# A change to a kernel

A Trainium2 kernel in raw Bass. Each change is traced through the code before it is run; then its result is given, and at the end why.

## The inputs

From the reference program:

~~~python
D_MODEL = 1024
BATCH = 1
SEQ = 256
DEPTH = 1
DEC_BATCH = 8
DEC_SEQ = 8
PAST_LEN = 2048
PAGE_SIZE = 128
D_CONF = D_MODEL
CONF_KERNEL = 31
D_SSM = D_MODEL
SSM_HEAD_DIM = 64
SSM_HEADS = D_SSM // SSM_HEAD_DIM
SSM_GROUPS = 2
SSM_HPG = SSM_HEADS // SSM_GROUPS
SSM_STATE = 128
SSM_CONV = 4
SSD_CHUNK = 128
XBC_DIM = D_SSM + 2 * SSM_GROUPS * SSM_STATE
D_MIX = D_CONF + D_SSM
IN_COLS = 2 * D_CONF + D_SSM + XBC_DIM + SSM_HEADS
MOE_GROUPS = 4
EXPERTS_PER_GROUP = 8
N_EXPERTS = MOE_GROUPS * EXPERTS_PER_GROUP
TOP_K_INNER = 2
D_EXPERT = D_MODEL // 2
EPS = 1e-6
kernel_name = 'hymba_conformer_ssd_hmoe_step'
~~~

The reference program's inputs, by name, type and shape:

~~~text
x_prompt: float32 [1, 256, 1024]
x_sample: float32 [8, 8, 1024]
state_conf_conv: float32 [1, 8, 30, 1024]
state_ssm_conv: float32 [1, 8, 3, 1536]
state_ssm: float32 [1, 8, 16, 64, 128]
ln_mix: float32 [1, 1024]
w_in: float32 [1, 1024, 4624]
conf_dw_w: float32 [1, 31, 1024]
conf_dw_b: float32 [1, 1024]
conf_ln_g: float32 [1, 1024]
conf_ln_b: float32 [1, 1024]
ssm_conv_w: float32 [1, 4, 1536]
ssm_conv_b: float32 [1, 1536]
ssm_dt_bias: float32 [1, 16]
ssm_a_log: float32 [1, 16]
ssm_d: float32 [1, 16]
ssm_norm_g: float32 [1, 1024]
w_out: float32 [1, 2048, 1024]
ln_ffn: float32 [1, 1024]
router_group_w: float32 [1, 1024, 4]
router_group_b: float32 [1, 4]
router_expert_w: float32 [1, 4, 1024, 8]
router_expert_b: float32 [1, 4, 8]
expert_w_gate: float32 [1, 32, 1024, 512]
expert_w_up: float32 [1, 32, 1024, 512]
expert_w_down: float32 [1, 32, 512, 1024]
ln_final: float32 [1024]
~~~

## The kernel

This version passes the check below. Parts that the changes do not touch are left out, as marked.

~~~python
from contextlib import ExitStack
import concourse.bass as bass
from concourse import mybir
ALU = mybir.AluOpType
ACT = mybir.ActivationFunctionType
AX = mybir.AxisListType
F32 = mybir.dt.float32
I32 = mybir.dt.int32
P = 128
D = 1024
KD = D // P
TP = 256
NB, TB = 8, 8
TS = NB * TB
T = TP + TS
TILES = [(0, 128), (128, 128), (256, 64)]
NC = D // P
KW = 31
HIST = KW - 1
SW = 4
SH = SW - 1
H, HD, NS, G = 16, 64, 128, 2
XBC = D + 2 * G * NS
XC_N = XBC // P
C_UA, C_UB, C_Z, C_X, C_DT = 0, D, 2 * D, 3 * D, 3 * D + XBC
SEQ_W = HIST + TB
U_W = HIST + TP + NB * SEQ_W
XSEQ_W = SH + TB
X_W = SH + TP + NB * XSEQ_W
EPS = 1e-6
NE, EG, NG = 32, 8, 4
# ... lines 32 to 37 stand in the diff
UNITS = ["ub0", "ua0", "ub1", "ua1", "x0", "x1", "x2", "z0", "z1", "o0", "o1", "o2", "o3"]
N_MIX = len(UNITS)
# ... lines 40 to 49 stand in the diff
        if c == 0:
            jobs += [(("dtT",), "act")]
        if c == 1:
            jobs += [(("ut", q), "act") for q in range(2)] + [(("us", q), "act") for q in range(2)]
    for c in range(NC):
        jobs += [(("in", "z", c), "act")]
        if c == 1:
            jobs += [(("xtail", q), "act") for q in range(3)] + [(("xs", q), "act") for q in range(3)]
    jobs += [(("mean",), "dve"), (("var",), "act")]
    for r in range(3):
        jobs += [(("xT", r, q), "dve") for q in range(2)] + [(("bT", r), "dve")]
        jobs += [(("acum", r), "dve"), (("cb", r), "dve")]
        jobs += [(("seg", r, q), "dve") for q in range(4)]
# ... lines 63 to 83 left out
JOBS = bank_jobs()
J = {name: n for n, (name, _) in enumerate(JOBS)}
# ... lines 86 to 89 left out
def build(nc, A, O):
    hn_dram = nc.dram_tensor("hn_scratch", (T, D), F32).ap()
    ye_dram = nc.dram_tensor("ye_scratch", (T * 4, D // 2), F32).ap()
    with ExitStack() as ctx:
# ... lines 94 to 96 left out
        def S(name):
            if name not in sems:
                sems[name] = ctx.enter_context(nc.semaphore("s_" + name))
            return sems[name]
        bank = [ctx.enter_context(nc.psum_tensor(f"bank{i}", [P, 512], F32)) for i in range(8)]
        ring = sb("ring", [P, R, UNIT])
        xt = sb("xt", [P, 3, D])
# ... lines 104 to 107 left out
        vv = sb("vv", [P, NC, T])
        xc = sb("xc", [P, XC_N, T])
# ... lines 110 to 112 left out
        ident = sb("ident", [P, P])
        tri = sb("tri", [P, P])
        later = sb("later", [P, P])
        before = sb("before", [P, P])
# ... lines 117 to 120 left out
        par = sb("par", [P, NC, N_PAR])
        spar = sb("spar", [P, XC_N, SW + 1])
        lnmix = sb("lnmix", [P, KD])
        lnffn = sb("lnffn", [P, KD])
        dtb = sb("dtb", [P, H])
        alog = sb("alog", [P, H])
        dsk = sb("dsk", [P, NC])
        xs = sb("xs", [P, XC_N, TS])
# ... lines 129 to 136 left out
        u_seq = u[:, :, HIST + TP:].rearrange("p c (b w) -> p c b w", b=NB)
        ht = ra[:, NC * U_W:].rearrange("p (k t) -> p k t", k=KD)
        xb = rb[:, :].rearrange("p (c t) -> p c t", c=XC_N)
        xb_seq = xb[:, :, SH + TP:].rearrange("p c (b w) -> p c b w", b=NB)
        pst, sst, sstate = yf[0:N_PAR, 0:D], zf[0:SW + 1, 0:XBC], vf[0:NB * SH, 0:XBC]
        cstate = [xcf[0:4 * HIST, D * h:D * h + D] for h in range(2)]
        sig = [yf[:, D + T * b:D + T * b + T] for b in range(2)]
        uac = [yf[:, D + 2 * T + T * b:D + 2 * T + T * b + T] for b in range(1)]
        usc = vv[:, :, TP:T]
        tmp = xtf[:, 0:XC_N * TS]
# ... lines 147 to 159 left out
        hp = ra[:, 3072:4096].rearrange("p (c n) -> p c n", c=NC)
        hpt = ra[:, 4096:5120].rearrange("p (c n) -> p c n", c=NC)
        h0t = [hp, hpt]
        h0 = [ra[:, 5120:6144], ra[:, 6144:7168], xtf[:, D:2 * D], xtf[:, 2 * D:3 * D]]
        h0 = [v.rearrange("p (b n) -> p b n", b=NB) for v in h0]
# ... lines 165 to 205 left out
        def bc(ap, shape):
            return ap.to_broadcast(shape)
        def wait(eng, sem, value):
            if isinstance(value, int) and value <= 0:
                return
            eng.wait_ge(sem, value)
        def wait_apart(eng, sem, value):
            eng.wait_ge(S("ident"), 1)
            eng.wait_ge(sem, value)
        filled = S("filled")
        free = {"act": S("act_read"), "dve": S("dve_read")}
        def take(pe, *name):
            n = J[name]
            if n >= 8:
                pe.wait_ge(free[JOBS[n - 8][1]], RANK[n - 8] + 1)
            return bank[n % 8]
        def got(eng, *name):
            eng.wait_ge(filled, J[name] + 1)
            return bank[J[name] % 8]
# ... lines 225 to 227 left out
        def after_read(eng, *name):
            eng.wait_ge(*read_of(name))
        ring_in = [S(f"ring_in{s}") for s in range(R)]
        def landed(eng, unit):
            n = UNITS.index(unit)
            eng.wait_ge(ring_in[n % R], 16 * (n // R + 1))
            return ring[:, n % R, :]
        slot_pre = [len([n for n in range(N_MIX) if n % R == s]) for s in range(R)]
        u_slot = [(N_MIX + m) % R for m in range(R)]
        ctx.enter_context(nc.allow_non_contiguous_dma(reason="small parameters and state rows"))
        block = ctx.enter_context(nc.Block())
        w_in = A["w_in"][0].rearrange("(p k) c -> p k c", k=KD)
        w_out = A["w_out"][0].rearrange("(c p) n -> p c n", p=P)
        def expert_src(m, e):
            w = [A["expert_w_gate"], A["expert_w_up"], A["expert_w_down"]][m % 3]
            v = w[0, bass.ds(e, 1)].rearrange("e a b -> (e a) b")
# ... lines 244 to 252 stand in the diff
            col = {"ub": C_UB, "ua": C_UA, "x": C_X, "z": C_Z}
            def slot_free(n):
                if n >= R:
                    old = UNITS[n - R]
                    if old == "o3":
                        sp_.wait_ge(filled, J[("outs",)] + 1)
                    elif old[0] == "o":
                        sp_.wait_ge(S("wo_used"), int(old[1]) + 1)
                    else:
                        sp_.wait_ge(filled, J[last[old]] + 1)
            for n, unit in enumerate(UNITS):
                slot_free(n)
                kind, i = unit[:-1], int(unit[-1])
                if kind == "o":
                    dst, src = ring[:, n % R, :].rearrange("p (c n) -> p c n", c=4), w_out[:, 4 * i:4 * i + 4, :]
                else:
# ... lines 269 to 277 stand in the diff
                    sp_.wait_ge(S("gu_done") if m % 3 < 2 else S("dn_done"), 2 * i + b - 1)
                    sp_.dma_start(ring[:, u_slot[m], :], expert_src(m, 2 * i + b)).then_inc(ring_in[u_slot[m]], 16)
            sp_.wait_ge(S("count_ready"), 1)
            over = sp_.value_load(mcount[0:1, 0:1], min_val=0, max_val=T)
            with sp_.If(over > CAP):
                sp_.wait_ge(S("dn_done"), NE)
                with sp_.Fori(0, MAXPASS - 1) as q:
                    with sp_.Fori(0, NE) as e:
                        sp_.wait_ge(S("sl_next"), q * NE + e + 1)
                        for m in range(3):
                            sp_.dma_start(ring[:, m, :], expert_src(m, e)).then_inc(S("sl_w"), 16)
            sp_.wait_ge(S("ye_all"), 1)
            sp_.wait_ge(S("dn_done"), NE)
            ye_tok = ye_dram.rearrange("(t c) n -> t (c n)", c=4)
            for r, (t0, n) in enumerate(TILES):
                sp_.dma_start(ring[0:n, r, 0:2 * D], ye_tok[t0:t0 + n, :]).then_inc(S("ye_in"), 16)
            for r, (t0, n) in enumerate(TILES):
                sp_.wait_ge(S("y_final"), r + 1)
# ... lines 296 to 301 stand in the diff
            def link(ins):
                own[0] += 1
                ins.then_inc(S("pool_own"), 1)
                pool.wait_ge(S("pool_own"), own[0])
# ... lines 306 to 308 left out
            for m in (ident, before, later):
# ... lines 310 to 312 left out
            pool.memset(u[:, :, 0:HIST], 0.0)
            link(pool.memset(xb[:, :, 0:SH], 0.0))
            sel = lambda o, pat, op, fill, base, cm: pool.affine_select(
                out=o, in_=o, compare_op=op, fill=fill, base=base, pattern=pat, channel_multiplier=cm)
            sel(ident[:, :], [[-1, P]], ALU.not_equal, 1.0, 0, 1).then_inc(S("ident"), 1)
# ... lines 318 to 322 left out
            for m in (trib, laterb):
                v = m[:, :].rearrange("p (b i) -> p b i", b=NB)
                link(sel(v, [[-TB, NB], [0, TB]], ALU.is_ge, 0.0, 0, 1))
                link(sel(v, [[TB, NB], [0, TB]], ALU.is_ge, 0.0, TB - 1, -1))
            for half in range(2):
                v = bmask[32 * half:32 * half + 32, :]
                link(sel(v, [[-TB, 4]], ALU.is_ge, 0.0, 0, 1))
                link(sel(v, [[TB, 4]], ALU.is_ge, 0.0, TB - 1, -1))
            pool.memset(dtk[:, :, :], 0.0).then_inc(S("consts"), 1)
            for c in range(NC):
                b = c % 2
                after_read(pool, "in", "a", c)
                pool.tensor_tensor(u[:, c, HIST:HIST + TP], uac[b][:, 0:TP], sig[b][:, 0:TP], ALU.mult)
                link(pool.tensor_tensor(usc[:, c, :], uac[b][:, TP:T], sig[b][:, TP:T], ALU.mult))
                pool.tensor_copy(u_seq[:, c, :, HIST:], usc[:, c, :].rearrange("p (b t) -> p b t", b=NB))\
# ... lines 338 to 400 stand in the diff
            for g in range(NG):
                pool.dma_start(wr[:, :, NG + EG * g:NG + EG * g + EG],
                               A["router_expert_w"][0, g].rearrange("(p k) n -> p k n", k=KD))\
                    .then_inc(S("wr_in"), 16)
            pool.dma_start(rbias[:, 0:NG], A["router_group_b"].to_broadcast([P, NG])).then_inc(S("wr_in"), 16)
            pool.dma_start(rbias[:, NG:], A["router_expert_b"].rearrange("a g e -> a (g e)").to_broadcast([P, NE]))\
                .then_inc(S("wr_in"), 16)
            pool.wait_ge(S("y_done"), 1)
            pool.iota(slotno[:, :].rearrange("p (a s) -> p a s", a=2), [[0, 2], [1, CAP]], base=0,
                      channel_multiplier=0, allow_small_or_imprecise_dtypes=True)
            pool.iota(desc4, [[-1, NG]], base=NG, channel_multiplier=0, allow_small_or_imprecise_dtypes=True)
            pool.iota(desc8, [[-1, EG]], base=EG, channel_multiplier=0, allow_small_or_imprecise_dtypes=True)
            pool.iota(tokid, [[P, 3]], base=0, channel_multiplier=1, allow_small_or_imprecise_dtypes=True)
            link(pool.memset(halfrow, 2 * BIG))
            link(pool.memset(halfrow[CAP:P, :], 2 * BIG + 1))
# ... lines 416 to 421 left out
            def carry_wait(w):
                pool.tensor_tensor(wait_word[:, w:w + 1], halfrow, halfrow, ALU.add)
# ... lines 424 to 427 left out
            def scatter_dma(b, sem):
                pool.indirect_dma_start(ye_dram[:, :], bass.IndirectOffsetOnAxis(ap=scur[b][:, 0:1], axis=0),
                                        yo[b], None, bounds_check=4 * T - 1, oob_is_err=False)\
                    .then_inc(sem, 16)
# ... lines 432 to 455 left out
            with pool.If(over > CAP):
                pool.memset(gat[0], 0.0).then_inc(S("sl_next"), 1)
                with pool.Fori(0, MAXPASS - 1) as q:
                    pool.wait_ge(S("sl_idx"), q + 1)
                    carry_wait(2)
                    with pool.Fori(0, NE) as e:
# ... lines 462 to 469 left out
                        pool.wait_ge(S("sl_y"), n + 1)
                        carry_wait(4)
                        scatter_dma(0, S("sl_sc"))
                        pool.wait_ge(S("sl_sc"), 16 * (n + 1))
# ... lines 474 to 482 stand in the diff
            for r, (t0, n) in enumerate(TILES):
                pe.wait_ge(S("xn"), r + 1)
                for q in range(2):
# ... lines 486 to 510 stand in the diff
                pt = take(pe, *name)
                if unit is None:
                    w, m = wdt, H
                else:
                    w, m = landed(pe, unit).rearrange("p (k c) -> p k c", k=KD)[:, :, P * c:P * c + P], P
                for k in range(KD):
                    ins = pe.matmul(pt[0:m, 0:T], w[:, k, :], ht[:, k, :], start=k == 0, stop=k == KD - 1)
# ... lines 518 to 523 stand in the diff
            for c in range(XC_N):
                project(("in", "x", c), f"x{c // 4}", c % 4)
                if c == 0:
                    after_read(pe, "in", "dt", 0)
                    pt = take(pe, "dtT")
                    for r, (t0, n) in enumerate(TILES):
                        ins = pe.transpose(pt[0:n, H * r:H * r + H], dtr[:, t0:t0 + n], ident[0:H, 0:H])
                    ins.then_inc(filled, 1)
                if c == 1:
                    pe.wait_ge(S("glu"), NC)
                    for q in range(2):
                        pt = take(pe, "ut", q)
                        for k in range(4):
                            ins = pe.transpose(pt[0:HIST, P * k:P * k + P], u[:, 4 * q + k, TP:TP + HIST],
                                               ident[:, :])
                        ins.then_inc(filled, 1)
                    for q in range(2):
                        pt = take(pe, "us", q)
                        for k in range(4):
                            ins = pe.transpose(pt[0:TS, P * k:P * k + P], usc[:, 4 * q + k, :], ident[:, :])
                        ins.then_inc(filled, 1)
            for c in range(NC):
                project(("in", "z", c), f"z{c // 4}", c % 4)
                if c == 1:
                    after_read(pe, "in", "x", XC_N - 1)
                    for q in range(3):
                        pt = take(pe, "xtail", q)
                        for k in range(4):
                            ins = pe.transpose(pt[0:SH, P * k:P * k + P], xb[:, 4 * q + k, TP:TP + SH], ident[:, :])
                        ins.then_inc(filled, 1)
                    for q in range(3):
                        pt = take(pe, "xs", q)
                        for k in range(4):
# ... lines 557 to 563 stand in the diff
            ins.then_inc(filled, 1)
            pe.wait_ge(S("vsq"), 1)
            pt = take(pe, "var")
            for c in range(NC):
                ins = pe.matmul(pt[:, 0:T], ones[:, :], yt[:, c, :], start=c == 0, stop=c == NC - 1)
            ins.then_inc(filled, 1)
            pe.wait_ge(S("xact"), 1)
            for r, (t0, n) in enumerate(TILES):
                m_tri, m_later = (tri, later) if r < 2 else (trib, laterb)
                tt = toks(r)
                for q in range(2):
                    pt = take(pe, "xT", r, q)
                    for k in range(4):
                        ins = pe.transpose(pt[0:n, P * k:P * k + P], xc[:, 4 * q + k, tt], ident[:, :])
# ... lines 578 to 642 left out
            pt = take(pe, "yds")
            for k in range(NC):
                for hh in range(2):
                    hd = 2 * k + hh
                    ins = pe.matmul(pt[64 * hh:64 * hh + 64, TS * k:TS * k + TS],
                                    xdt[0:TS, 2, HD * hd:HD * hd + HD], segs[:, hd, :], start=True, stop=True)
            ins.then_inc(filled, 1)
            pe.wait_ge(S("xw"), 3)
# ... lines 651 to 657 stand in the diff
                        ins = pe.transpose(pt[:, P * k:P * k + P], h0[c % 4][:, 4 * q + k, :], ident[:, :])
                    ins.then_inc(filled, 1)
                for q in range(2):
                    pt = take(pe, "sts", c, q)
# ... lines 662 to 665 left out
                after_read(pe, "h0T", c, 1)
                pt = take(pe, "yos", c)
                for b in range(NB):
                    ins = pe.matmul(pt[:, TB * b:TB * b + TB], h0t[c % 2][:, b, :],
                                    xc[:, NC + G + g, TP + TB * b:TP + TB * b + TB], start=True, stop=True)
# ... lines 671 to 729 left out
            slot_values(take(pe, "slots")).then_inc(filled, 1)
            after_read(pe, "slots")
            pe.wait_ge(free["act"], len([1 for _, who in JOBS if who == "act"]))
# ... lines 733 to 781 left out
            with pe.If(over > CAP):
                pe.wait_ge(S("xgt"), NE + 1)
                pe.wait_ge(S("yo"), NE)
                with pe.Fori(0, MAXPASS - 1) as q:
# ... lines 786 to 788 left out
                    with pe.Fori(0, NE) as e:
# ... lines 790 to 795 left out
                        gate_up(0, ring[:, 0, :], ring[:, 1, :]).then_inc(S("sl_gu"), 1)
                        wait_apart(pe, S("sl_hid"), n + 1)
                        hidden_T(0).then_inc(S("sl_hT"), 1)
                        pe.wait_ge(S("sl_hidt"), n + 1)
# ... lines 800 to 830 stand in the diff
            pt = got(act, "spar")
            act.activation(spar[:, :, :].rearrange("p c r -> p (c r)"), pt[:, 0:60], ACT.Copy)
            act.wait_ge(S("consts"), 1)
            for c in range(XC_N):
                ins = act.activation(xb_seq[:, c, :, 0:SH],
                                     pt[:, 60 + 24 * c:84 + 24 * c].rearrange("p (b t) -> p b t", b=NB), ACT.Copy)
            ins.then_inc(free["act"], 1)
            for h in range(2):
                for q in range(2):
                    pt = got(act, "cst", h, q)
                    for c in range(4):
                        ins = act.activation(u_seq[:, 4 * q + c, 4 * h:4 * h + 4, 0:HIST],
                                             pt[:, 120 * c:120 * c + 120].rearrange("p (b t) -> p b t", b=4), ACT.Copy)
                    ins.then_inc(free["act"], 1)
# ... lines 845 to 854 stand in the diff
            act.wait_ge(S("glu"), NC)
            act.activation(dtr, pt[0:H, 0:T], ACT.Copy).then_inc(free["act"], 1)
            def rows_out(dst, pt, q):
                act.activation(dst[:, 512 * q:512 * q + 512], pt[0:dst.shape[0], :], ACT.Copy)\
                    .then_inc(free["act"], 1)
            for c in range(XC_N):
                pt = got(act, "in", "x", c)
                act.activation(xb[:, c, SH:SH + TP], pt[:, 0:TP], ACT.Copy)
                act.activation(xs[:, c, :], pt[:, TP:T], ACT.Copy).then_inc(free["act"], 1)
                if c == 0:
                    pt = got(act, "dtT")
                    for r in range(3):
                        n = TILES[r][1]
                        ins = act.activation(dtk[0:n, r, :], pt[0:n, H * r:H * r + H], ACT.Copy)
                    ins.then_inc(free["act"], 1)
                if c == 1:
# ... lines 871 to 875 left out
                    act.dma_start(O["new_conf_conv_prompt"][0, 0], ut_rows).then_inc(S("u_out"), 16)
                    for b in range(NB):
                        act.dma_start(O["new_conf_conv_sample"][0, b, HIST - TB:HIST, :],
                                      us_rows[TB * b:TB * b + TB, :]).then_inc(S("u_out"), 16)
            for c in range(NC):
                pt = got(act, "in", "z", c)
                act.activation(zz[:, c, :], pt[:, 0:T], ACT.Silu).then_inc(free["act"], 1)
                if c == 1:
# ... lines 884 to 888 left out
                    act.dma_start(O["new_ssm_conv_prompt"][0, 0], xtail_rows).then_inc(S("x_out"), 16)
                    for t in range(SH):
                        act.dma_start(O["new_ssm_conv_sample"][0, :, t, :], xs_rows[TB - SH + t:TS:TB, :])\
                            .then_inc(S("x_out"), 16)
            act.wait_ge(S("xconv"), XC_N)
            act.wait_ge(S("xconv_s"), 1)
# ... lines 895 to 902 left out
            act.wait_ge(S("x_out"), 16 * (1 + SH))
            act.activation(yt[:, :, :], vv[:, :, :], ACT.Square).then_inc(S("vsq"), 1)
            pt = got(act, "var")
            act.activation(yt[:, 0, :], pt[:, 0:T], ACT.Sqrt, scale=1.0 / D, bias=ssq[:, 7:8]).then_inc(free["act"], 1)
# ... lines 907 to 911 left out
            for r, (t0, n) in enumerate(TILES):
# ... lines 913 to 915 left out
                act.activation(dte[0:n, :], na[0:n, H:2 * H], ACT.Exp, scale=-1.0).then_inc(S("dte"), 1)
# ... lines 917 to 921 left out
                if r == 1:
                    for q in range(2):
                        pt = got(act, "eb", r, q)
                        act.activation(eb[:, 4 * q:4 * q + 4, :], pt[:, :].rearrange("p (c i) -> p c i", c=4), ACT.Exp)\
                            .then_inc(free["act"], 1)
                    for q in range(2):
                        pt = got(act, "hpT", q)
                        act.activation(hpt[:, 4 * q:4 * q + 4, :], pt[:, :].rearrange("p (c i) -> p c i", c=4),
                                       ACT.Copy).then_inc(free["act"], 1)
                if r == 2:
                    act.wait_ge(S("hp_done"), 1)
                    pt = got(act, "eb", r, 0)
                    act.activation(ebs, pt[:, :].rearrange("p (c i) -> p c i", c=NC), ACT.Exp)\
                        .then_inc(free["act"], 1)
            act.wait_ge(S("hp_out"), 16)
            for c in range(NC):
                if c >= 2:
                    act.wait_ge(filled, J[("yos", c - 2)] + 1)
                for q in range(2):
                    pt = got(act, "h0T", c, q)
                    act.activation(h0t[c % 2][:, 4 * q:4 * q + 4, :], pt[:, :].rearrange("p (b n) -> p b n", b=4),
                                   ACT.Copy).then_inc(free["act"], 1)
            act.wait_ge(S("gated"), 1)
            act.activation(sq, yt[:, :, :], ACT.Square).then_inc(S("ysq"), 1)
            for g, name in enumerate(("rms", "rms1")):
                pt = got(act, name)
                act.activation(rs[:, g, :], pt[:, 0:T], ACT.Sqrt, scale=1.0 / (D // G), bias=ssq[:, 7:8])\
                    .then_inc(free["act"], 1)
# ... lines 950 to 957 left out
            act.dma_start(gfin, A["ln_final"].rearrange("(a d) -> a d", a=1).to_broadcast([P, D])).then_inc(S("gfin_in"), 16)
            for r, (t0, n) in enumerate(TILES):
                act.wait_ge(S("hn"), r + 1)
                act.dma_start(hn_dram[t0:t0 + n, :], hn[0:n, r, :]).then_inc(S("hn_out"), 16)
# ... lines 962 to 990 left out
            act.wait_ge(S("keep_out"), 16)
            act.wait_ge(S("u_out"), 16 * (1 + NB))
        @block.vector
        def _(dve):
            own = [0]
            def link(ins):
                own[0] += 1
                ins.then_inc(S("dve_own"), 1)
                dve.wait_ge(S("dve_own"), own[0])
            tt_ = lambda out, a, b, op: dve.tensor_tensor(out, a, b, op)
            stt = lambda out, a, s_, b, op0, op1: dve.scalar_tensor_tensor(out=out, in0=a, scalar=s_, in1=b,
                                                                           op0=op0, op1=op1)
            dve.wait_ge(S("rt"), 1)
            link(dve.reciprocal(rst[:, 3:6], rst[:, 0:3]))
# ... lines 1005 to 1011 stand in the diff
                    v = pt[:, :].rearrange("p (k t) -> p k t", k=4)[:, :, 0:n]
                    tt_(ht[:, 4 * q:4 * q + 4, toks(r)], v,
                        bc(lnmix[:, 4 * q:4 * q + 4].unsqueeze(2), [P, 4, n]), ALU.mult).then_inc(free["dve"], 1)
            def conv(src, dst, w, bias_row, taps, chunks, ready, sem, step):
                n = 0
                for c0 in range(0, chunks, 2):
                    ready(c0 + 1)
                    for k in range(taps):
                        for c in (c0, c0 + 1):
                            v, o = src[:, c, k:k + TP], dst[:, c, 0:TP]
                            if k == 0:
                                ins = dve.tensor_scalar(o, v, w[:, c, 0:1], w[:, c, bias_row:bias_row + 1],
                                                        ALU.mult, ALU.add)
                            else:
                                dve.wait_ge(step, n if k == taps - 1 and c > c0 else n - 1)
                                ins = stt(o, v, w[:, c, k:k + 1], o, ALU.mult, ALU.add)
                            if k < taps - 1:
                                ins.then_inc(step, 1)
                                n += 1
                            else:
                                ins.then_inc(sem, 1)
            after_read(dve, "par")
            conv(u, vv, par, R_DWB, KW, NC, lambda c: dve.wait_ge(S("glu"), c + 1), S("conv"), S("tap"))
            after_read(dve, "dtT")
            dve.wait_ge(S("ssm_in"), 16 * 5)
            dve.wait_ge(S("consts"), 1)
            link(tt_(dtk[:, :, :], dtk[:, :, :], bc(dtb[:, :].unsqueeze(1), [P, 3, H]), ALU.add))
            d48 = dtk[:, :, :].rearrange("p r h -> p (r h)")
# ... lines 1040 to 1045 stand in the diff
            link(tt_(sp[:, 1, :], sp[:, 1, :], sp[:, 2, :], ALU.mult))
            link(tt_(sp[:, 2, :], sp[:, 1, :], sp[:, 1, :], ALU.mult))
            link(dve.tensor_scalar(sp[:, 3, :], sp[:, 2, :], 1.0 / 17, None, ALU.mult))
            for k in (15, 13, 11, 9, 7, 5, 3):
                link(stt(sp[:, 3, :], sp[:, 3, :], 1.0 / k, sp[:, 2, :], ALU.add, ALU.mult))
            link(stt(sp[:, 3, :], sp[:, 3, :], 1.0, sp[:, 1, :], ALU.add, ALU.mult))
            link(dve.tensor_scalar(sp[:, 4, :], d48, 0.0, None, ALU.max))
            link(stt(d48, sp[:, 3, :], 2.0, sp[:, 4, :], ALU.mult, ALU.add))
            stt(dta[:, :, :], dtk[:, :, :], -1.0, bc(alog[:, :].unsqueeze(1), [P, 3, H]), ALU.mult, ALU.mult)\
                .then_inc(S("dta"), 1)
            pt = got(dve, "mean")
            stt(vv[:, :, :], bc(pt[:, 0:T].unsqueeze(1), [P, NC, T]), -1.0 / D, vv[:, :, :], ALU.mult, ALU.add)\
                .then_inc(free["dve"], 1)
            after_read(dve, "mean")
            dve.sem_inc(S("v_mean"), 1)
            after_read(dve, "var")
            link(dve.reciprocal(yt[:, 0, :], yt[:, 0, :]))
            tt_(vv[:, :, :], vv[:, :, :], bc(yt[:, 0:1, :], [P, NC, T]), ALU.mult).then_inc(S("v_norm"), 1)
            dve.wait_ge(S("v_norm"), 1)
            dve.wait_ge(S("x_out"), 16 * (1 + SH))
            for r, (t0, n) in enumerate(TILES):
                sg, m_tri = (seg, tri) if r < 2 else (segs, trib)
                for q in range(2):
                    pt = got(dve, "xT", r, q)
                    tt_(xdt[0:n, r, 512 * q:512 * q + 512].rearrange("p (h c) -> p h c", h=8),
                        pt[0:n, :].rearrange("p (h c) -> p h c", h=8),
                        bc(dtk[0:n, r, 8 * q:8 * q + 8].unsqueeze(2), [n, 8, HD]), ALU.mult).then_inc(free["dve"], 1)
                pt = got(dve, "bT", r)
                dve.tensor_copy(bt[0:n, r, :], pt[0:n, 0:G * NS]).then_inc(free["dve"], 1)
                pt = got(dve, "acum", r)
                dve.tensor_scalar(na[0:n, :], pt[0:n, 0:2 * H], -1.0, None, ALU.mult).then_inc(free["dve"], 1)
                pt = got(dve, "cb", r)
                tt_(cbm[0:n, :, 0:n], pt[0:n, 0:2 * P].rearrange("p (g i) -> p g i", g=G)[:, :, 0:n],
                    bc(m_tri[0:n, 0:n].unsqueeze(1), [n, G, n]), ALU.mult).then_inc(free["dve"], 1)
                after_read(dve, "cb", r)
                for q in range(4):
# ... lines 1082 to 1086 left out
                    ins.then_inc(free["dve"], 1)
                dve.wait_ge(S("dte"), r + 1)
                if r > 0:
                    dve.wait_ge(filled, J[("st", r - 1, 1)] + 1)
                tt_(xw[0:n, :].rearrange("p (h c) -> p h c", h=H), xdt[0:n, r, :].rearrange("p (h c) -> p h c", h=H),
                    bc(dte[0:n, :].unsqueeze(2), [n, H, HD]), ALU.mult).then_inc(S("xw"), 1)
# ... lines 1093 to 1098 left out
                if r == 1:
                    after_read(dve, "eb", 1, 1)
                    for q in range(2):
                        pt = got(dve, "yo", q)
                        tt_(yt[:, 4 * q:4 * q + 4, toks(r)], c4(pt), eb[:, 4 * q:4 * q + 4, :], ALU.mult)\
                            .then_inc(free["dve"], 1)
                    after_read(dve, "yo", 1)
                if r < 2:
                    for q in range(2):
# ... lines 1108 to 1110 left out
                        ins.then_inc(free["dve"], 1)
                    for q in range(2):
# ... lines 1113 to 1120 left out
                        ins.then_inc(free["dve"], 1)
                    if r == 1:
                        after_read(dve, "st", 1, 1)
                        dve.sem_inc(S("hp_done"), 1)
            dve.wait_ge(filled, J[("yd", 1, 1)] + 1)
# ... lines 1126 to 1128 left out
            dve.tensor_copy(yt[:, :, TP:T], pt[:, :].rearrange("p (c i) -> p c i", c=NC)).then_inc(free["dve"], 1)
            after_read(dve, "yds")
            after_read(dve, "eb", 2, 0)
            for c in range(NC):
                for q in range(2):
# ... lines 1134 to 1139 left out
                    ins.then_inc(free["dve"], 1)
                after_read(dve, "sts", c, 1)
                dve.sem_inc(S("h0_new"), 1)
# ... lines 1143 to 1145 left out
                tt_(ebs[:, c, :], ebs[:, c, :], pt[:, 0:TS], ALU.mult).then_inc(free["dve"], 1)
# ... lines 1147 to 1160 left out
            dve.wait_ge(S("x_again"), 48)
            for r in range(2):
                for q in range(2):
                    pt = got(dve, "out", r, q)
                    v = xt[:, r, 512 * q:512 * q + 512]
                    tt_(v, v, pt[:, :], ALU.add).then_inc(free["dve"], 1)
                after_read(dve, "out", r, 1)
                dve.sem_inc(S("x2"), 1)
# ... lines 1169 to 1172 left out
            ins.then_inc(free["dve"], 1)
            after_read(dve, "outs")
            dve.sem_inc(S("x2"), 1)
# ... lines 1176 to 1180 left out
            for r, (t0, n) in enumerate(TILES):
                for q in range(2):
                    pt = got(dve, "h2", r, q)
                    v = pt[:, :].rearrange("p (k t) -> p k t", k=4)[:, :, 0:n]
                    tt_(h2t[:, 4 * q:4 * q + 4, toks(r)], v,
                        bc(lnffn[:, 4 * q:4 * q + 4].unsqueeze(2), [P, 4, n]), ALU.mult).then_inc(free["dve"], 1)
# ... lines 1187 to 1190 left out
            tt_(lg[0:TS, 2, :], pt[0:TS, 72:108], rbias[0:TS, :], ALU.add).then_inc(free["dve"], 1)
# ... lines 1192 to 1229 left out
            tt_(aa, e1, e2, ALU.add).then_inc(S("chosen"), 1)
            pt = got(dve, "rank")
            dve.tensor_copy(pos, pt[:, 0:3 * NE].rearrange("p (r n) -> p r n", r=3))
            dve.tensor_copy(cnt, pt[:, 3 * NE:4 * NE]).then_inc(free["dve"], 1)
# ... lines 1234 to 1256 left out
            slot_indices(got(dve, "slots")).then_inc(free["dve"], 1)
            after_read(dve, "slots")
            dve.sem_inc(S("idx"), 1)
# ... lines 1260 to 1304 left out
            for r, (t0, n) in enumerate(TILES):
                link(tt_(xt[0:n, r, :], xt[0:n, r, :], ring[0:n, r, 0:D], ALU.add))
                tt_(xt[0:n, r, :], xt[0:n, r, :], ring[0:n, r, D:2 * D], ALU.add).then_inc(S("x3"), 1)
# ... lines 1308 to 1326 left out
    arrays, ins, outs = {}, {}, {}
# ... lines 1328 to 1330 left out
        ins[name] = nc.dram_tensor(f"in_{name}", a.shape, mybir.dt.from_np(a.dtype), kind="ExternalInput").ap()
# ... lines 1332 to 1336 left out
~~~

## The check

Each version is built for the chip and then run in the instruction-level simulator with its race detector on. The run must end, and the outputs must be finite and agree with the reference within bounds. A version can fail by a data race, a semaphore race, a deadlock, NaN or inf, wrong values, a read of memory that it has not written, or a refusal by the build. The simulator fills memory that was never written with NaN and refuses most reads of bytes that still belong to an earlier tile.

## Change 1, to the kernel above

~~~diff
--- before.py
+++ after.py
@@ -32,6 +32,7 @@
 FE = 512
 CAP = 64
 MAXPASS = T // CAP
+NC_POOL = 5
 BIG = 8192.0
 R = 6
 UNIT = 4096
@@ -40,10 +41,12 @@
 R_DWB, R_LNG, R_LNB, R_NG, N_PAR = KW, KW + 1, KW + 2, KW + 3, KW + 4
 def bank_jobs():
     jobs = [(("xt", r, q), "dve") for r in range(3) for q in range(2)]
-    jobs += [(("par",), "act"), (("spar",), "act")]
-    jobs += [(("cst", h, q), "act") for h in range(2) for q in range(2)]
     for c in range(NC):
-        jobs += [(("in", "b", c), "act"), (("in", "a", c), "act")]
+        jobs += [(("in", "b", c), "act")]
+        if c == 0:
+            jobs += [(("par",), "act"), (("spar",), "act")]
+            jobs += [(("cst", h, q), "act") for h in range(2) for q in range(2)]
+        jobs += [(("in", "a", c), "act")]
     jobs += [(("in", "dt", 0), "act")]
     for c in range(XC_N):
         jobs += [(("in", "x", c), "act")]
@@ -244,9 +247,13 @@
             return v.rearrange("(p k) f -> p (k f)", p=P)
         @block.sync
         def _(sp_):
-            for r, (t0, n) in enumerate(TILES):
+            def load_x(r, sem):
+                t0, n = TILES[r]
                 src = A["x_prompt"][0, t0:t0 + n, :] if r < 2 else A["x_sample"].rearrange("b t d -> (b t) d")
-                sp_.dma_start(xt[0:n, r, :], src).then_inc(S("x_in"), 16)
+                sp_.dma_start(xt[0:n, r, :], src).then_inc(sem, 16)
+            for r in range(3):
+                load_x(r, S(f"x_in{r}"))
+            sp_.dma_start(lnmix[:, :], A["ln_mix"].rearrange("a (p k) -> (a p) k", k=KD)).then_inc(S("mix_in"), 16)
             last = {"ub0": ("in", "a", 3), "ua0": ("in", "a", 3), "ub1": ("in", "a", 7), "ua1": ("in", "a", 7),
                     "x0": ("in", "x", 3), "x1": ("in", "x", 7), "x2": ("in", "x", 11),
                     "z0": ("in", "z", 3), "z1": ("in", "z", 7)}
@@ -269,9 +276,49 @@
                     c0 = col[kind] + 512 * i
                     dst, src = ring[:, n % R, :].rearrange("p (k c) -> p k c", k=KD), w_in[:, :, c0:c0 + 512]
                 sp_.dma_start(dst, src).then_inc(ring_in[n % R], 16)
-            for m in range(R):
+                if n == 1:
+                    ld = lambda dst, src: sp_.dma_start(dst, src).then_inc(S("par_in"), 16)
+                    ld(pst[0:KW, :], A["conf_dw_w"][0])
+                    for row, name in ((R_DWB, "conf_dw_b"), (R_LNG, "conf_ln_g"), (R_LNB, "conf_ln_b"),
+                                      (R_NG, "ssm_norm_g")):
+                        ld(pst[row:row + 1, :], A[name])
+                    ld(sst[0:SW, :], A["ssm_conv_w"][0])
+                    ld(sst[SW:SW + 1, :], A["ssm_conv_b"])
+                    ld(sstate, A["state_ssm_conv"][0].rearrange("b t c -> (b t) c"))
+                    for h in range(2):
+                        ld(cstate[h], A["state_conf_conv"][0, 4 * h:4 * h + 4].rearrange("b t c -> (b t) c"))
+            def first_expert_unit(m):
                 slot_free(N_MIX + m)
                 sp_.dma_start(ring[:, u_slot[m], :], expert_src(m, m // 3)).then_inc(ring_in[u_slot[m]], 16)
+            pair = lambda t, c: t[0, :, 2 * c:2 * c + 2].rearrange("b h p n -> (h p) b n")
+            def h0_load(c):
+                sp_.dma_start(h0[c % 4], pair(A["state_ssm"], c)).then_inc(S(f"h0_in{c % 4}"), 16)
+            sp_.wait_ge(S("conv"), NC)
+            sp_.wait_ge(S("conv_s"), 2)
+            sp_.wait_ge(filled, J[("in", "z", NC - 1)] + 1)
+            for c in range(2):
+                h0_load(c)
+            sp_.wait_ge(S("x_out"), 16 * (1 + SH))
+            for c in range(2, 4):
+                h0_load(c)
+            first_expert_unit(0)
+            first_expert_unit(1)
+            sp_.wait_ge(S("hp_done"), 1)
+            sp_.dma_start(O["new_ssm_prompt"][0, 0].rearrange("(c h) p n -> (h p) c n", c=NC), hp)\
+                .then_inc(S("hp_out"), 16)
+            for c in range(NC):
+                sp_.wait_ge(S("h0_new"), c + 1)
+                sp_.dma_start(pair(O["new_ssm_sample"], c), h0[c % 4]).then_inc(S(f"h0_out{c % 4}"), 16)
+                if c + 4 < NC:
+                    sp_.wait_ge(S(f"h0_out{c % 4}"), 16)
+                    h0_load(c + 4)
+            for k in range(2, 4):
+                sp_.wait_ge(S(f"h0_out{k}"), 32)
+            sp_.wait_ge(filled, J[("sts", NC - 1, 1)] + 1)
+            for r in range(3):
+                load_x(r, S("x_again"))
+            for m in range(2, R):
+                first_expert_unit(m)
             with sp_.Fori(1, NE // 2) as i:
                 for m in range(R):
                     b = m // 3
@@ -296,6 +343,9 @@
                 dst = O["y_prompt"][0, t0:t0 + n, :] if r < 2 else O["y_sample"].rearrange("b t d -> (b t) d")
                 sp_.dma_start(dst, xt[0:n, r, :]).then_inc(S("y_out"), 16)
             sp_.wait_ge(S("y_out"), 48)
+            sp_.wait_ge(S("hp_out"), 16)
+            for k in range(4):
+                sp_.wait_ge(S(f"h0_out{k}"), 32)
         @block.gpsimd
         def _(pool):
             own = [0]
@@ -338,63 +388,20 @@
                     .then_inc(S("glu"), 1)
             pool.wait_ge(S("glu"), NC)
             pool.wait_ge(*read_of(("cst", 1, 1)))
-            w4 = lambda w, k, n: bc(w[:, :, k:k + 1].unsqueeze(3), [P, n, NB, TB])
-            acc = vv[:, :, TP:T].rearrange("p c (b t) -> p c b t", b=NB)
-            tmp4 = tmp[:, 0:NC * TS].rearrange("p (c b t) -> p c b t", c=NC, b=NB)
+            w4 = lambda w, k, n: bc(w[:, 0:n, k:k + 1].unsqueeze(3), [P, n, NB, TB])
+            acc = vv[:, 0:NC_POOL, TP:T].rearrange("p c (b t) -> p c b t", b=NB)
+            tmp4 = tmp[:, 0:NC_POOL * TS].rearrange("p (c b t) -> p c b t", c=NC_POOL, b=NB)
             pool.wait_ge(filled, J[("us", 1)] + 1)
-            link(pool.tensor_tensor(acc, u_seq[:, :, :, 0:TB], w4(par, 0, NC), ALU.mult))
-            link(pool.tensor_tensor(acc, acc, w4(par, R_DWB, NC), ALU.add))
+            link(pool.tensor_tensor(acc, u_seq[:, 0:NC_POOL, :, 0:TB], w4(par, 0, NC_POOL), ALU.mult))
+            link(pool.tensor_tensor(acc, acc, w4(par, R_DWB, NC_POOL), ALU.add))
             for k in range(1, KW):
-                link(pool.tensor_tensor(tmp4, u_seq[:, :, :, k:k + TB], w4(par, k, NC), ALU.mult))
+                link(pool.tensor_tensor(tmp4, u_seq[:, 0:NC_POOL, :, k:k + TB], w4(par, k, NC_POOL), ALU.mult))
                 ins = pool.tensor_tensor(acc, acc, tmp4, ALU.add)
                 if k < KW - 1:
                     link(ins)
                 else:
                     ins.then_inc(S("conv_s"), 1)
             pool.wait_ge(S("conv_s"), 1)
-            after_read(pool, "in", "x", XC_N - 1)
-            link(pool.tensor_copy(xb_seq[:, :, :, SH:], xs[:, :, :].rearrange("p c (b t) -> p c b t", b=NB)))
-            acc = xc[:, :, TP:T].rearrange("p c (b t) -> p c b t", b=NB)
-            tmp4 = tmp.rearrange("p (c b t) -> p c b t", c=XC_N, b=NB)
-            pool.wait_ge(S("u_out"), 16 * (1 + NB))
-            link(pool.tensor_tensor(acc, xb_seq[:, :, :, 0:TB], w4(spar, 0, XC_N), ALU.mult))
-            link(pool.tensor_tensor(acc, acc, w4(spar, SW, XC_N), ALU.add))
-            for k in range(1, SW):
-                link(pool.tensor_tensor(tmp4, xb_seq[:, :, :, k:k + TB], w4(spar, k, XC_N), ALU.mult))
-                ins = pool.tensor_tensor(acc, acc, tmp4, ALU.add)
-                if k < SW - 1:
-                    link(ins)
-                else:
-                    ins.then_inc(S("xconv_s"), 1)
-            pool.wait_ge(S("xconv_s"), 1)
-            def h0_load(c):
-                for b in range(NB):
-                    pool.dma_start(h0[c % 4][:, b, :], A["state_ssm"][0, b, 2 * c:2 * c + 2].rearrange(
-                        "h p n -> (h p) n")).then_inc(S(f"h0_in{c % 4}"), 16)
-            pool.wait_ge(S("conv"), NC)
-            pool.wait_ge(filled, J[("in", "z", NC - 1)] + 1)
-            for c in range(2):
-                h0_load(c)
-            pool.wait_ge(S("x_out"), 16 * (1 + SH))
-            for c in range(2, 4):
-                h0_load(c)
-            pool.wait_ge(S("hp_done"), 1)
-            pool.dma_start(O["new_ssm_prompt"][0, 0].rearrange("(c h) p n -> (h p) c n", c=NC), hp)\
-                .then_inc(S("hp_out"), 16)
-            for c in range(NC):
-                pool.wait_ge(S("h0_new"), c + 1)
-                for b in range(NB):
-                    pool.dma_start(O["new_ssm_sample"][0, b, 2 * c:2 * c + 2].rearrange("h p n -> (h p) n"),
-                                   h0[c % 4][:, b, :]).then_inc(S(f"h0_out{c % 4}"), 16)
-                if c + 4 < NC:
-                    pool.wait_ge(S(f"h0_out{c % 4}"), 16 * NB)
-                    h0_load(c + 4)
-            for k in range(2, 4):
-                pool.wait_ge(S(f"h0_out{k}"), 2 * 16 * NB)
-            pool.wait_ge(filled, J[("sts", NC - 1, 1)] + 1)
-            for r, (t0, n) in enumerate(TILES):
-                src = A["x_prompt"][0, t0:t0 + n, :] if r < 2 else A["x_sample"].rearrange("b t d -> (b t) d")
-                pool.dma_start(xt[0:n, r, :], src).then_inc(S("x_again"), 16)
             pool.wait_ge(S("gated"), 1)
             pool.dma_start(wr[:, :, 0:NG], A["router_group_w"][0].rearrange("(p k) n -> p k n", k=KD))\
                 .then_inc(S("wr_in"), 16)
@@ -474,9 +481,6 @@
                         carry_wait(5)
                         pool.memset(gcur[1], 0).then_inc(S("sl_next"), 1)
             pool.memset(gat[0], 0.0).then_inc(S("ye_all"), 1)
-            pool.wait_ge(S("hp_out"), 16)
-            for k in range(4):
-                pool.wait_ge(S(f"h0_out{k}"), 2 * 16 * NB)
         @block.tensor
         def _(pe):
             pe.wait_ge(S("ident"), 1)
@@ -486,25 +490,6 @@
                     pt = take(pe, "xt", r, q)
                     for k in range(4):
                         ins = pe.transpose(pt[:, P * k:P * k + n], xt[0:n, r, 4 * q + k:D:KD], ident[0:n, 0:n])
-                    ins.then_inc(filled, 1)
-            pe.wait_ge(S("par_in"), 16 * 11)
-            pt = take(pe, "par")
-            for c in range(NC):
-                ins = pe.transpose(pt[:, N_PAR * c:N_PAR * (c + 1)], pst[:, P * c:P * c + P],
-                                   ident[0:N_PAR, 0:N_PAR])
-            ins.then_inc(filled, 1)
-            pt = take(pe, "spar")
-            for c in range(XC_N):
-                pe.transpose(pt[:, 5 * c:5 * c + 5], sst[:, P * c:P * c + P], ident[0:5, 0:5])
-                ins = pe.transpose(pt[:, 60 + 24 * c:84 + 24 * c], sstate[:, P * c:P * c + P], ident[0:24, 0:24])
-            ins.then_inc(filled, 1)
-            for h in range(2):
-                for q in range(2):
-                    pt = take(pe, "cst", h, q)
-                    for c in range(4):
-                        cc = 4 * q + c
-                        ins = pe.transpose(pt[:, 120 * c:120 * c + 120], cstate[h][:, P * cc:P * cc + P],
-                                           ident[0:120, 0:120])
                     ins.then_inc(filled, 1)
             pe.wait_ge(*read_of(("xt", 2, 1)))
             def project(name, unit, c):
@@ -518,6 +503,26 @@
                 ins.then_inc(filled, 1)
             for c in range(NC):
                 project(("in", "b", c), f"ub{c // 4}", c % 4)
+                if c == 0:
+                    pe.wait_ge(S("par_in"), 16 * 10)
+                    pt = take(pe, "par")
+                    for c in range(NC):
+                        ins = pe.transpose(pt[:, N_PAR * c:N_PAR * (c + 1)], pst[:, P * c:P * c + P],
+                                           ident[0:N_PAR, 0:N_PAR])
+                    ins.then_inc(filled, 1)
+                    pt = take(pe, "spar")
+                    for c in range(XC_N):
+                        pe.transpose(pt[:, 5 * c:5 * c + 5], sst[:, P * c:P * c + P], ident[0:5, 0:5])
+                        ins = pe.transpose(pt[:, 60 + 24 * c:84 + 24 * c], sstate[:, P * c:P * c + P], ident[0:24, 0:24])
+                    ins.then_inc(filled, 1)
+                    for h in range(2):
+                        for q in range(2):
+                            pt = take(pe, "cst", h, q)
+                            for c in range(4):
+                                cc = 4 * q + c
+                                ins = pe.transpose(pt[:, 120 * c:120 * c + 120], cstate[h][:, P * cc:P * cc + P],
+                                                   ident[0:120, 0:120])
+                            ins.then_inc(filled, 1)
                 project(("in", "a", c), f"ua{c // 4}", c % 4)
             pe.wait_ge(S("wdt_in"), 16)
             project(("in", "dt", 0), None, 0)
@@ -557,7 +562,7 @@
                             ins = pe.transpose(pt[0:TS, P * k:P * k + P], xs[:, 4 * q + k, :], ident[:, :])
                         ins.then_inc(filled, 1)
             pe.wait_ge(S("conv"), NC)
-            pe.wait_ge(S("conv_s"), 1)
+            pe.wait_ge(S("conv_s"), 2)
             pt = take(pe, "mean")
             for c in range(NC):
                 ins = pe.matmul(pt[:, 0:T], ones[:, :], vv[:, c, :], start=c == 0, stop=c == NC - 1)
@@ -651,7 +656,7 @@
             pe.wait_ge(S("bm"), 1)
             for c in range(NC):
                 g = c // 4
-                pe.wait_ge(S(f"h0_in{c % 4}"), 16 * NB * (c // 4 + 1))
+                pe.wait_ge(S(f"h0_in{c % 4}"), 16 * (c // 4 + 1))
                 for q in range(2):
                     pt = take(pe, "h0T", c, q)
                     for k in range(4):
@@ -800,31 +805,24 @@
                         down(0, ring[:, 2, :]).then_inc(S("sl_dn"), 1)
         @block.scalar
         def _(act):
-            ld = lambda dst, src, sem="par_in": act.dma_start(dst, src).then_inc(S(sem), 16)
-            ld(pst[0:KW, :], A["conf_dw_w"][0])
-            for row, name in ((R_DWB, "conf_dw_b"), (R_LNG, "conf_ln_g"), (R_LNB, "conf_ln_b"), (R_NG, "ssm_norm_g")):
-                ld(pst[row:row + 1, :], A[name])
-            ld(sst[0:SW, :], A["ssm_conv_w"][0])
-            ld(sst[SW:SW + 1, :], A["ssm_conv_b"])
-            ld(sstate, A["state_ssm_conv"][0].rearrange("b t c -> (b t) c"))
-            for h in range(2):
-                ld(cstate[h], A["state_conf_conv"][0, 4 * h:4 * h + 4].rearrange("b t c -> (b t) c"))
-            ld(lnmix[:, :], A["ln_mix"].rearrange("a (p k) -> (a p) k", k=KD))
-            row = lambda name, n: A[name][0:1, :].to_broadcast([P, n])
-            ld(dtb[:, :], row("ssm_dt_bias", H), "ssm_in")
-            ld(alog[:, :], row("ssm_a_log", H), "ssm_in")
-            for hh in range(2):
-                ld(dsk[64 * hh:64 * hh + 64, :], A["ssm_d"][0:1, hh:H:2].to_broadcast([HD, NC]), "ssm_in")
-            ld(lnffn[:, :], A["ln_ffn"].rearrange("a (p k) -> (a p) k", k=KD), "ssm_in")
-            act.dma_start(O["new_conf_conv_sample"][0, :, 0:HIST - TB, :], A["state_conf_conv"][0, :, TB:HIST, :])\
-                .then_inc(S("keep_out"), 16)
-            act.wait_ge(S("x_in"), 48)
             act.wait_ge(S("eps"), 1)
             for r, (t0, n) in enumerate(TILES):
+                act.wait_ge(S(f"x_in{r}"), 16)
                 act.activation(yf[0:n, D:2 * D], xt[0:n, r, :], ACT.Square, accum_out=ssq[0:n, r:r + 1])\
                     .then_inc(S("sq"), 1)
                 act.wait_ge(S("sq"), r + 1)
             act.activation(rst[:, 0:3], ssq[:, 0:3], ACT.Sqrt, scale=1.0 / D, bias=ssq[:, 7:8]).then_inc(S("rt"), 1)
+            ld = lambda dst, src: act.dma_start(dst, src).then_inc(S("ssm_in"), 16)
+            row = lambda name, n: A[name][0:1, :].to_broadcast([P, n])
+            ld(dtb[:, :], row("ssm_dt_bias", H))
+            ld(alog[:, :], row("ssm_a_log", H))
+            for hh in range(2):
+                ld(dsk[64 * hh:64 * hh + 64, :], A["ssm_d"][0:1, hh:H:2].to_broadcast([HD, NC]))
+            ld(lnffn[:, :], A["ln_ffn"].rearrange("a (p k) -> (a p) k", k=KD))
+            act.dma_start(O["new_conf_conv_sample"][0, :, 0:HIST - TB, :], A["state_conf_conv"][0, :, TB:HIST, :])\
+                .then_inc(S("keep_out"), 16)
+            pt = got(act, "in", "b", 0)
+            act.activation(sig[0], pt[:, 0:T], ACT.Sigmoid).then_inc(free["act"], 1)
             pt = got(act, "par")
             act.activation(par[:, :, :].rearrange("p c r -> p (c r)"), pt[:, 0:NC * N_PAR], ACT.Copy)\
                 .then_inc(free["act"], 1)
@@ -845,10 +843,11 @@
             act.dma_start(wdt, w_in[:, :, C_DT:C_DT + H]).then_inc(S("wdt_in"), 16)
             for c in range(NC):
                 b = c % 2
-                pt = got(act, "in", "b", c)
-                if c >= 2:
-                    act.wait_ge(S("glu"), c - 1)
-                act.activation(sig[b], pt[:, 0:T], ACT.Sigmoid).then_inc(free["act"], 1)
+                if c > 0:
+                    pt = got(act, "in", "b", c)
+                    if c >= 2:
+                        act.wait_ge(S("glu"), c - 1)
+                    act.activation(sig[b], pt[:, 0:T], ACT.Sigmoid).then_inc(free["act"], 1)
                 pt = got(act, "in", "a", c)
                 act.activation(uac[b], pt[:, 0:T], ACT.Copy).then_inc(free["act"], 1)
             pt = got(act, "in", "dt", 0)
@@ -1005,7 +1004,7 @@
             for r, (t0, n) in enumerate(TILES):
                 dve.tensor_scalar(xt[0:n, r, :], xt[0:n, r, :], rst[0:n, 3 + r:4 + r], None, ALU.mult)\
                     .then_inc(S("xn"), 1)
-            dve.wait_ge(S("par_in"), 16 * 11)
+            dve.wait_ge(S("mix_in"), 16)
             for r, (t0, n) in enumerate(TILES):
                 for q in range(2):
                     pt = got(dve, "xt", r, q)
@@ -1040,6 +1039,27 @@
             stt(sp[:, 0, :], d48, -1.0, d48, ALU.mult, ALU.max).then_inc(S("dt_abs"), 1)
             dve.wait_ge(S("u_out"), 16 * (1 + NB))
             conv(xb, xc, spar, SW, SW, XC_N, lambda c: after_read(dve, "in", "x", c), S("xconv"), S("xtap"))
+            link(dve.tensor_copy(xb_seq[:, :, :, SH:], xs[:, :, :].rearrange("p c (b t) -> p c b t", b=NB)))
+            seqs = lambda t, c: t[:, c, TP:T].rearrange("p (b t) -> p b t", b=NB)
+            def conv_seqs(src, dst, w, bias_row, taps, chunks, sem, step):
+                n = 0
+                for k in range(taps):
+                    for c in chunks:
+                        v, o = src[:, c, :, k:k + TB], seqs(dst, c)
+                        if k == 0:
+                            ins = dve.tensor_scalar(o, v, w[:, c, 0:1], w[:, c, bias_row:bias_row + 1],
+                                                    ALU.mult, ALU.add)
+                        else:
+                            dve.wait_ge(step, n - len(chunks) + 1)
+                            ins = stt(o, v, w[:, c, k:k + 1], o, ALU.mult, ALU.add)
+                        ins.then_inc(step, 1)
+                        n += 1
+                dve.wait_ge(step, n)
+                dve.sem_inc(sem, 1)
+            dve.wait_ge(filled, J[("us", 1)] + 1)
+            after_read(dve, "cst", 1, 1)
+            conv_seqs(u_seq, vv, par, R_DWB, KW, range(NC_POOL, NC), S("conv_s"), S("stap"))
+            conv_seqs(xb_seq, xc, spar, SW, SW, range(XC_N), S("xconv_s"), S("xstap"))
             dve.wait_ge(S("dt_exp"), 1)
             link(dve.tensor_scalar(sp[:, 2, :], sp[:, 1, :], 2.0, None, ALU.add))
             link(dve.reciprocal(sp[:, 2, :], sp[:, 2, :]))
~~~

### Trace

1. The hunks in order.
 - `NC_POOL = 5` is added.
 - `bank_jobs` moves `par`, `spar` and the four `cst` jobs between `("in","b",0)` and `("in","a",0)`.
 - The sync queue's own x loads now signal `x_in0..2`, and it takes over several transfers: `lnmix` on `mix_in`, ten parameter loads on `par_in`, the `h0` loads and stores, `hp`, `x_again`. Expert units are split 2 and 4.
 - The tail waits on `hp_out` and `h0_out` move to sync.
 - GpSimd convolves chunks 0–4 only and loses the x convolution and state traffic.
 - TensorE's `par`, `spar` and `cst` transposes move inside the `c` loop. `conv_s` is awaited at 2 and `h0_in` at 16 per load.
 - ScalarE loses the parameter loads and takes `("in","b",0)` before `par`.
 - VectorE waits on `mix_in` and gains `conv_seqs` for `conv_s` and `xconv_s`.

2. Job numbers. `xt` is 0–5, `("in","b",0)` 6, `par` 7, `spar` 8, `cst` 9–12, `("in","a",0)` 13, b1 14, a1 15, b2 16, a2 17, b3 18, a3 19, b4 20, a4 21. The bank is the number mod 8: a0 is bank 5, a3 bank 3, a4 bank 5. ScalarE's order (b0, par, spar, cst, a0) agrees with this list, so the ranks agree with the read counts.

3. Load counts. `par_in` gets 1 + 4 + 2 + 1 + 2 = 10 loads, and TensorE waits for `16 * 10`. `ssm_in` gets dtb, alog, two dsk and lnffn, five in all, matching `16 * 5`. `lnmix` has its own `mix_in`, 16. Each `x_in{r}` has one DMA. The Trainium skill's DMA page says only the full 16 per transfer means landed, and each of these waits asks for its full total. These counts close.

4. Could TensorE wait for parameters that sync cannot issue? The parameter loads come at `if n == 1:`, and `slot_free` waits only for `n >= R`, with R = 6. Nothing blocks them. `pst` occupies `yf[0:N_PAR, 0:D]`, while ScalarE's squares and `sig[0]` start at column D. No overlap.

5. TensorE's moved block, traced as Python. The outer loop is `for c in range(NC):`. At c = 0, `project(("in", "b", c), f"ub{c // 4}", c % 4)` fills job 6. Then `if c == 0:` runs `for c in range(NC):`, then `for c in range(XC_N):`, then inside the `cst` loops `for c in range(4):`. These are plain loops in the same function, not comprehensions. Is the outer value restored before the next line? Nothing restores it: the last inner loop leaves c = 3, and the next statement is `project(("in", "a", c), f"ua{c // 4}", c % 4)`. On this trip that is `("in","a",3)`.

6. What that trip does. `take` gives n = 19, waits for the read of job 11 (`cst` 1,0), and returns bank 3. The weights are columns 384–511 of `ua0`. `filled` rises from 13 to 14 at its end. The outer iterator then gives c = 1, and later trips are correct; the c = 3 trip writes job 19 again into bank 3. The number of increments to `filled` is unchanged, so no wait starves here and no deadlock follows. Both writes to bank 3 come after ScalarE's read of job 11, so that bank has no race either.

7. What ScalarE reads for a0. `pt = got(act, "in", "a", c)` with c = 0 waits for `filled` at 14, satisfied by the misplaced projection, and returns bank 13 % 8 = 5. Then `act.activation(uac[b], pt[:, 0:T], ACT.Copy)` reads columns 0–319 of bank 5. Who wrote them? Only job 5, `("xt",2,1)`, has used bank 5. Its transposes write `pt[:, P * k:P * k + n]` with n = 64: columns 0–63, 128–191, 256–319 and 384–447. Columns 64–127 and 192–255 were never written in this run.

8. Does anything else reach those columns earlier? The next job on bank 5 is a4, n = 21, which waits for the read of job 13. So ScalarE's copy precedes it on every schedule. VectorE's read of job 5 is ordered too, by `pe.wait_ge(*read_of(("xt", 2, 1)))` before the projections. There is no bank conflict, only wrong contents.

9. Propagation. The stated fill makes those columns NaN, and an ACTIVATE copy carries them into `uac[0]`. GpSimd multiplies `uac[b][:, 0:TP]` by `sig[b][:, 0:TP]` into `u[:, 0, ...]`, and the 31-tap convolution spreads them into `vv`, where the `mean` matmul over chunks touches every channel. The remaining columns hold finite stale transposes of x. NaN therefore reaches the outputs.

10. `conv_s` now has two incrementers: GpSimd's last add and VectorE's `dve.sem_inc(sem, 1)`. TensorE and sync wait for 2, which needs both. The retained `pool.wait_ge(S("conv_s"), 1)` can be met by either: VectorE's chunks 5–7 wait for `glu`, `us` and `cst`, none of which follows GpSimd's last add. That is a second fault, of the semaphore-race kind, but this wait comes after `wait_ge(S("glu"), NC)`, hence after ScalarE's bad copy for a0.

11. VectorE's new operands. `conv_seqs` on u writes `vv[:, 5:8, TP:T]`, which TensorE's `us` transposes have read by `J[("us", 1)] + 1`; history comes after `cst` 1,1. Step waits for u, three chunks: at tap 1, c = 5, n = 3 and the wait is for 1, which covers the same chunk's tap 0. At c = 7, n = 5 and the wait is for 3. At the last tap, c = 7, n = 92 and the wait is for 90. Each accumulator's previous write is covered. The copy to `xb_seq` is linked, after the x reads up to chunk 11. These close.

12. State traffic. Each `h0` load is one DMA, so `16 * (c // 4 + 1)` matches, and `h0_out{k}` ends at 32 for two stores. Units 4 and 5 of the experts move behind the h0 stores; TensorE's state work before that uses no later unit. Aliases declared in left-out lines cannot be checked here.

13. Ranking. The clobbered `c` is certain on every schedule and comes first: ScalarE's copy for a0 takes never-written PSUM columns, which hold the NaN fill. The two-source `conv_s` wait comes later. The forecast is a failure by NaN on the way, originating in a read of unwritten bank 5.

Verdict before the run: it produces NaN or inf (chance of passing: 2 in 100).

### Result

The version read memory that it had not written, or went out of bounds.

~~~text
RuntimeError: Attempt to read data for psum tensor bank5 (id: 6) accessed memory that's partially uninitialized
~~~

## Trying a fix

Steps 5 to 7 found this: the partially uninitialized read of `bank5` is ScalarE's copy of job 13, never filled because the inner loops left `c` at 3. Renaming them keeps the moved block. Step 10's `conv_s` wait, which either of two increments satisfies, must count both.

~~~diff
--- before.py
+++ after.py
@@ -402,5 +402,5 @@
                 else:
                     ins.then_inc(S("conv_s"), 1)
-            pool.wait_ge(S("conv_s"), 1)
+            pool.wait_ge(S("conv_s"), 2)
             pool.wait_ge(S("gated"), 1)
             pool.dma_start(wr[:, :, 0:NG], A["router_group_w"][0].rearrange("(p k) n -> p k n", k=KD))\
@@ -507,19 +507,19 @@
                     pe.wait_ge(S("par_in"), 16 * 10)
                     pt = take(pe, "par")
-                    for c in range(NC):
-                        ins = pe.transpose(pt[:, N_PAR * c:N_PAR * (c + 1)], pst[:, P * c:P * c + P],
+                    for j in range(NC):
+                        ins = pe.transpose(pt[:, N_PAR * j:N_PAR * (j + 1)], pst[:, P * j:P * j + P],
                                            ident[0:N_PAR, 0:N_PAR])
                     ins.then_inc(filled, 1)
                     pt = take(pe, "spar")
-                    for c in range(XC_N):
-                        pe.transpose(pt[:, 5 * c:5 * c + 5], sst[:, P * c:P * c + P], ident[0:5, 0:5])
-                        ins = pe.transpose(pt[:, 60 + 24 * c:84 + 24 * c], sstate[:, P * c:P * c + P], ident[0:24, 0:24])
+                    for j in range(XC_N):
+                        pe.transpose(pt[:, 5 * j:5 * j + 5], sst[:, P * j:P * j + P], ident[0:5, 0:5])
+                        ins = pe.transpose(pt[:, 60 + 24 * j:84 + 24 * j], sstate[:, P * j:P * j + P], ident[0:24, 0:24])
                     ins.then_inc(filled, 1)
                     for h in range(2):
                         for q in range(2):
                             pt = take(pe, "cst", h, q)
-                            for c in range(4):
-                                cc = 4 * q + c
-                                ins = pe.transpose(pt[:, 120 * c:120 * c + 120], cstate[h][:, P * cc:P * cc + P],
+                            for j in range(4):
+                                cc = 4 * q + j
+                                ins = pe.transpose(pt[:, 120 * j:120 * j + 120], cstate[h][:, P * cc:P * cc + P],
                                                    ident[0:120, 0:120])
                             ins.then_inc(filled, 1)
~~~

With `j` inside, `c` is still 0 at `project(("in", "a", c), ...)`, so job 13 fills bank 5 before ScalarE copies it. GpSimd's wait for 2 counts both increments, and VectorE's share depends on nothing GpSimd does after that wait, so no deadlock arises. The remaining risk is an alias in left-out lines: GpSimd now passes from the convolution straight to the `gated` wait, without the old state waits. Chance of passing: 77 in 100.

The patched version failed with a data race.

~~~text
RaceCondition: Single-core race (core 0)
WRITE(region_a) without proper synchronization with prior op READ(region_a) that updates s_h0_out1 to 32, but this WRITE only waited on s_h0_out1 >= 16. The prior op is SDMA packets on HWDGE queue of SP (qSPDynamicHW) engines 0,1,2,3,4,5,6,7,8,9,10,11,12,13,14,15 (#43 on engine 0).
Prior Instruction I-119 :  SP DMACopy wait:S[s_h0_new]>=6 out=[dt.float32@out_new_ssm_sample_set+81920:[[128, 128], [131072, 8], [1, 128]]] in=[dt.float32@region_a_set+6144:[[7280, 128], [128, 8], [1, 128]]] queue=qSPDynamicHW mode=Copy oob_is_err=True cce_op=AluOpType.bypass single_packet=False ant_dge_precooked=True  update:S[s_h0_out1]+=16
Current Instruction I-454 :  PL Iota wait:S[s_y_done]>=1 out=[dt.float32@region_a_set+6232:[[7280, 128], [1, 128]]] pattern=[[0, 2], [1, 64]] base=0 channel_multiplier=0 
~~~

### A second try, on top of the first

The first fault is gone; the run got past ScalarE's copy to a race that it hid. GpSimd's `Iota` after `y_done` writes `region_a` from 6232, inside `h0[1]`, which is `ra[:, 6144:7168]`. Sync's store of chunk 5 (`s_h0_new` >= 6) still reads there; only its increment of `s_h0_out1` to 32 shows completion, while GpSimd inherits just 16, from chunk 1. The change moved these stores to sync and deleted GpSimd's waits on `h0_out`. The old waits on buffers 2 and 3 also followed the earlier reads on the rings. Sync's own waits reach VectorE through `x_again`, likely after `y_done`. GpSimd therefore has to wait for 32 on all four buffers. Waiting before `gated` also covers its router loads, like the deleted waits.

~~~diff
--- before.py
+++ after.py
@@ -403,4 +403,6 @@
                     ins.then_inc(S("conv_s"), 1)
             pool.wait_ge(S("conv_s"), 2)
+            for k in range(4):
+                pool.wait_ge(S(f"h0_out{k}"), 32)
             pool.wait_ge(S("gated"), 1)
             pool.dma_start(wr[:, :, 0:NG], A["router_group_w"][0].rearrange("(p k) n -> p k n", k=KD))\
~~~

Each `h0_out` semaphore gets two increments of 16, so 32 counts both stores and the iota starts after every read of the state buffers. Sync issues the stores after `h0_new`, which needs nothing that GpSimd does after these waits, so no deadlock is expected. A further alias, of a tile declared in left-out lines, could still show on another engine, whose ordering formerly ran through GpSimd's state traffic. Chance of passing: 82 in 100.

The patched version passed the check.

The run confirms that the patched version passes; it was not run on a chip. The patch cures the lost projection and the missing order. Waiting before its `iota` would also mend the reported write; the tiles that the router loads fill are declared in left-out lines, so a need to cover those loads is not shown. "only its increment" is too strong: a later store's completion proves that read too. So is "has to wait for 32 on all four buffers": the stores run on the same rings, and the last one, from buffer 3, proves the reads of all the earlier ones. "likely after `y_done`" guesses at left-out lines.

## Why change 1 failed

First fault: in Python an inner loop over the same name rebinds the outer variable; before the change these loops stood outside it. On a chip (not run) a0's projection would be lost too: the Trainium skill's PSUM page says old contents persist, so stale values enter the product with `sig[0]`.

Second: a buffer may be rewritten only after its outgoing DMA has read it. Before the change, GpSimd's program order and waits on later stores supplied that order.

The trace in hindsight. For the first run the trace had the cause right and the predicted outcome wrong: the run stopped at the read.

Step 5 decided it, with step 7 giving the columns.

False:
- Step 9, "an ACTIVATE copy carries them into `uac[0]`" and "NaN therefore reaches the outputs": the message shows the read itself refused.
- Step 13, "a failure by NaN on the way": same.
- Step 12, "Units 4 and 5 of the experts move": `for m in range(2, R)` gives units 2 to 5.

Step 12 counted the stores but did not ask who reuses their buffers once GpSimd's waits are gone. The second run showed that an order is missing there, and the patched version passed with waits on all four semaphores.

Step 10's fault, two sources for `conv_s`, was mended in the first try together with the loop names, so no run shows it alone.

To carry over. When code is moved inside a Python loop that emits instructions, check whether its inner loops rebind the outer variable used after it. A `filled` counter that counts jobs will not reveal that the wrong bank was filled. When DMAs move to another queue, check which later accesses, on the old engine or on one ordered through it, relied on the waits that leave with them.
